# A change to a kernel

A Trainium2 kernel in Tile. Each change is traced through the code before it is run; then its result is given, and at the end why.

## The inputs

From the reference program:

~~~python
D_MODEL = 2048
BATCH = 1
SEQ = 256
DEPTH = 1
CHUNK = 64
Q_BLOCK = 128
N_MEM = 256
HG_HEADS = 16
HG_KDIM = 128
HG_VDIM = D_MODEL // HG_HEADS
HG_K = HG_HEADS * HG_KDIM
HG_V = HG_HEADS * HG_VDIM
MLA_HEADS = 16
Q_LORA = 512
KV_LORA = 512
QK_NOPE = 128
QK_ROPE = 64
V_HEAD = 128
MLA_QK = QK_NOPE + QK_ROPE
MLA_V = MLA_HEADS * V_HEAD
ROPE_THETA = 10000.0
XA_HEADS = 4
XA_HEAD_DIM = 128
XA_WIDTH = XA_HEADS * XA_HEAD_DIM
D_FF = 5632
FFN_RESIDUAL_WEIGHT = 0.5
EPS = 1e-6
IN_SPLITS = (HG_K, HG_K, HG_V, HG_V, Q_LORA, KV_LORA, QK_ROPE, D_MODEL, D_MODEL)
IN_DIM = HG_K + HG_K + HG_V + HG_V + Q_LORA + KV_LORA + QK_ROPE + D_MODEL + D_MODEL
kernel_name = 'hybrid_hgrn2_mla_macaron_sandwich_memory_block'
~~~

The reference program's inputs, by name, type and shape:

~~~text
x: float32 [1, 256, 2048]
mem: float32 [1, 256, 2048]
positions: int32 [1, 256]
hgrn_lb_logits: float32 [2, 2048]
ffn1_pre_g: float32 [1, 2048]
ffn1_w_gate: float32 [1, 2048, 5632]
ffn1_w_up: float32 [1, 2048, 5632]
ffn1_w_down: float32 [1, 5632, 2048]
ffn1_post_g: float32 [1, 2048]
mix_pre_g: float32 [1, 2048]
w_in: float32 [1, 2048, 13376]
hg_norm_g: float32 [1, 2048]
mla_q_norm_g: float32 [1, 512]
mla_w_q_up: float32 [1, 512, 3072]
mla_kv_norm_g: float32 [1, 512]
mla_w_kv_up: float32 [1, 512, 4096]
w_branch_a: float32 [1, 2048, 2048]
w_branch_b: float32 [1, 2048, 2048]
w_out: float32 [1, 2048, 2048]
mix_post_g: float32 [1, 2048]
xa_pre_g: float32 [1, 2048]
xa_mem_g: float32 [1, 2048]
xa_w_q: float32 [1, 2048, 512]
xa_w_k: float32 [1, 2048, 512]
xa_w_v: float32 [1, 2048, 512]
xa_w_o: float32 [1, 512, 2048]
xa_post_g: float32 [1, 2048]
ffn2_pre_g: float32 [1, 2048]
ffn2_w_gate: float32 [1, 2048, 5632]
ffn2_w_up: float32 [1, 2048, 5632]
ffn2_w_down: float32 [1, 5632, 2048]
ffn2_post_g: float32 [1, 2048]
~~~

## The kernel

This version passes the check below.

~~~python
import math
from contextlib import ExitStack
import concourse.bass as bass
import concourse.tile as tile
from concourse import mybir
from concourse._compat import with_exitstack
from concourse.masks import make_identity
F32 = mybir.dt.float32
F32R = mybir.dt.float32r
BF16 = mybir.dt.bfloat16
I32 = mybir.dt.int32
U8 = mybir.dt.uint8
AF = mybir.ActivationFunctionType
ALU = mybir.AluOpType
AX = mybir.AxisListType
P = 128
D = 2048
T = 256
KC = D // P
DFF = 5632
EPS = 1e-6
NBLK = DFF // 256
SEG = ((0, 12), (12, 22))
NEG = -1.0e30
SKEW = 2
HOLD = 1
TAIL = 5
WARM = 12
GCOL = {"ffn1": 0, "mix": 16, "xa": 32, "mem": 48, "ffn2": 64, "qn": 80, "kvn": 84, "hg": 88, "lb0": 104, "lb1": 120}
NGC = 136
GROW = {"ffn1": 0, "mix": 1, "xa": 2, "ffn2": 3}
class Layer:
    def __init__(self, ctx, tc, A):
        self.tc, self.nc, self.A = tc, tc.nc, A
        nc = self.nc
        ep = lambda name, bufs, **k: ctx.enter_context(tc.tile_pool(name=name, bufs=bufs, **k))
        self.cst = ep("cst", 1)
        self.small = ep("small", 4)
        self.wraw = ep("wraw", 4)
        self.wsp = ep("wsp", 3)
        self.xp = ep("xp", 4)
        self.hp = ep("hp", 4)
        self.sl = ep("sl", 1)
        self.t2 = ep("t2", 4)
        self.jk = ep("jk", 1)
        self.gb = ep("gb", 2)
        self.pg = ep("pg", 4, space=bass.MemoryType.PSUM)
        self.pm = ep("pm", 4, space=bass.MemoryType.PSUM)
        self.n = 0
        self.plan, self.at, self.ready = [], 0, 0
        self.spare = {}
        self.last_mm = None
        self.q = []
        self.pending = []
        self.later = []
        self.ident = self.cst.tile([P, P], F32, name="ident")
        make_identity(nc, self.ident)
        self.gc = self.cst.tile([P, NGC], F32, name="gc")
        nc.gpsimd.dma_start(out=self.gc, in_=A["gcol"])
    def nm(self, s):
        self.n += 1
        return f"{s}_{self.n}"
    SLOTS = {"A": 8, "B": 6, "G": 4, "C": 5}
    def slot(self, tag, s="s", dt=F32):
        return self.sl.tile([P, 1024], dt, name=self.nm(s), tag=tag, bufs=self.SLOTS[tag])
    def tmp(self, s="t", dt=F32):
        return self.t2.tile([P, 512], dt, name=self.nm(s), tag="t")
    def tmu(self, s):
        return self.t2.tile([P, 512], F32, name=self.nm(s), tag="u", bufs=3)
    def sm(self, n, s="m"):
        return self.small.tile([P, n], F32, name=self.nm(s), tag=f"sm{n}", bufs=8)
    def bank(self, s="pm"):
        return self.pm.tile([P, 512], F32, name=self.nm(s), tag="m")
    def feed(self, ahead):
        nc = self.nc
        while self.ready < min(self.at + ahead, len(self.plan)):
            src = self.plan[self.ready]
            spare = self.ready in self.spare
            n = src.shape[-1]
            raw = self.wraw.tile([P, n], F32, name=self.nm("raw"), tag="raw")
            nc.sync.dma_start(out=raw, in_=src)
            if spare:
                hi, lo = self.slot(self.spare[self.ready], "whi", F32R), self.slot(self.spare[self.ready], "wlo", F32R)
            else:
                hi = self.wsp.tile([P, n], F32R, name=self.nm("whi"), tag="whi")
                lo = self.wsp.tile([P, n], F32R, name=self.nm("wlo"), tag="wlo")
            self.last_hi = nc.scalar.activation(hi, raw, AF.Copy)
            nc.vector.tensor_tensor(lo, raw, hi.bitcast(F32), ALU.subtract)
            self.q.append((hi, lo))
            self.ready += 1
    def weights(self, behind=False):
        with self.tc.high_priority(), self.tc.issue_after(self.last_lo.ins) if behind else ExitStack():
            self.feed(1)
        self.at += 1
        return self.q.pop(0)
    def gemm(self, act, k0, k1, name="g", head=0, tail=0, warm=0):
        nc = self.nc
        ps = [self.pg.tile([P, 512], F32, name=self.nm(name), tag="g") for _ in range(2)]
        if warm:
            self.keep_warm(ps[1], warm)
        n = (k1 - k0) // 2
        groups = ([range(head)] if head else []) + [range(i, i + 1) for i in range(head, n - tail)] + ([range(n - tail, n)] if tail else [])
        for grp in groups:
            if grp[0] >= head and (grp[0] - head) % 2 == 0:
                self.settle(1)
            w = [self.weights(self.pending and grp[0] > head) for _ in grp]
            if self.later and self.later[0][0] <= self.at:
                with self.tc.issue_after(self.last_hi.ins):
                    self.later.pop(0)[1]()
            ks = [k0 + 2 * t + c for t in grp for c in range(2)]
            order = [(k, m) for k in ks for m in range(2)] if len(ks) == 2 else [(k, m) for m in range(2) for k in ks]
            for k, m in order:
                wh, wl = w[(k - ks[0]) // 2]
                c = slice(512 * ((k - k0) % 2), 512 * ((k - k0) % 2) + 512)
                ah, al = act(k, m)
                nc.tensor.matmul(ps[m], lhsT=ah, rhs=wh[:, c], start=(k == k0), stop=False)
                nc.tensor.matmul(ps[m], lhsT=ah, rhs=wl[:, c], start=False, stop=False)
                self.last_mm = nc.tensor.matmul(ps[m], lhsT=al, rhs=wh[:, c], start=False, stop=(k == k1 - 1))
        self.settle()
        return ps
    def keep_warm(self, ps, n):
        with self.tc.issue_after(self.last_mm.ins) if self.last_mm else ExitStack():
            for _ in range(n):
                self.nc.tensor.matmul(ps[:, :P], lhsT=self.ident, rhs=self.ident, start=True, stop=True)
    def rstd(self, ss, n, width):
        v = self.nc.vector
        a, y, t = self.sm(n, "ra"), self.sm(n, "ry"), self.sm(n, "rt")
        v.tensor_scalar(a, ss, 1.0 / width, EPS, ALU.mult, ALU.add)
        v.tensor_scalar(y.bitcast(I32), a.bitcast(I32), -0.5, 1597463007.0, ALU.mult, ALU.add)
        v.tensor_scalar(a, a, -0.5, None, ALU.mult)
        for i in range(3):
            if n == 1:
                v.scalar_tensor_tensor(t, y, a, y, ALU.mult, ALU.mult)
            else:
                v.tensor_tensor(t, y, y, ALU.mult)
                v.tensor_tensor(t, t, a, ALU.mult)
            v.scalar_tensor_tensor(y, t, 1.5, y, ALU.add, ALU.mult)
        return y
    def rstd_tile(self, ss, m, width):
        s = self.sm(1, "s1")
        self.nc.vector.tensor_reduce(s, ss[:, 4 * m : 4 * m + 4], axis=AX.X, op=ALU.add)
        return self.rstd(s, 1, width)
    def part_split(self, hi, lo, ps, scale=None):
        nc = self.nc
        if scale is not None:
            nc.scalar.activation(hi, ps, AF.Copy, scale=scale)
            nc.vector.scalar_tensor_tensor(lo, ps, scale, hi.bitcast(F32), ALU.mult, ALU.subtract)
        else:
            nc.scalar.activation(hi, ps, AF.Copy)
            nc.vector.tensor_tensor(lo, ps, hi.bitcast(F32), ALU.subtract)
    def gain_split(self, hi, lo, pieces):
        nc = self.nc
        for o, ps, g in pieces:
            ins = nc.scalar.activation(hi[:, o], ps, AF.Identity, scale=self.gc[:, g : g + 1])
        for o, ps, g in pieces:
            self.last_lo = nc.vector.scalar_tensor_tensor(lo[:, o], ps, self.gc[:, g : g + 1], hi[:, o].bitcast(F32), ALU.mult, ALU.subtract)
        return ins
    def turn(self, h, hi, lo):
        nc = self.nc
        b, o = self.tmp("hb"), self.tmp("hT")
        nc.vector.transpose(b, h)
        bv = b.rearrange("p (m c q t) -> p m c q t", m=2, c=2, q=4)
        ov = o.rearrange("p (c m x t) -> p m c x t", c=2, m=2, x=4)
        def strips(x):
            for q in range(4):
                nc.scalar.activation(ov[32 * q : 32 * q + 32, :, :, x, :], bv[32 * x : 32 * x + 32, :, :, q, :], AF.Copy)
        self.defer([lambda x=x: strips(x) for x in range(4)] + [lambda: self.part_split(hi, lo, o)])
    def defer(self, jobs):
        self.later += [(self.at + 3, f) for f in jobs]
    def turn_heads(self, ps, r, name, swap):
        nc = self.nc
        o = self.slot("A", name)
        ov = o.rearrange("p (c m x t) -> p m c x t", c=4, m=2, x=4)
        def strips(b, m, half):
            bv = b.rearrange("p (c q t) -> p c q t", c=4, q=4)
            for x in (2 * half, 2 * half + 1):
                for q in range(4):
                    to, src = ov[32 * q : 32 * q + 32, m, :, x, :], bv[32 * x : 32 * x + 32, :, q, :]
                    if (x + q) % 2 == 0:
                        nc.scalar.activation(to, src, AF.Copy)
                    else:
                        nc.vector.tensor_copy(to, src)
        for m in range(2):
            a, b = self.tmu("ta"), self.tmu("tb")
            nc.scalar.activation(a, ps[m], AF.Identity, scale=r[m])
            nc.vector.transpose(b, a)
            self.defer([lambda b=b, m=(1 - m if swap else m), x=x: strips(b, m, x) for x in range(2)])
        return o
    def block_T(self, hi, lo, x, gcols=None, scale=None):
        for half in range(2):
            ps = self.bank("pT")
            for c in range(2):
                for m in range(2):
                    self.nc.tensor.transpose(
                        ps[:, c * 256 + m * P : c * 256 + m * P + P],
                        x[:, m * 512 + (2 * half + c) * P : m * 512 + (2 * half + c + 1) * P],
                        self.ident,
                    )
            if gcols is None:
                s = slice(512 * half, 512 * half + 512)
                self.part_split(hi[:, s], lo[:, s], ps, scale=scale)
            else:
                k = 2 * half
                ins = self.gain_split(hi, lo, [(slice(256 * (k + c), 256 * (k + c) + 256), ps[:, 256 * c : 256 * c + 256], gcols + k + c) for c in range(2)])
        return ins if gcols is not None else None
    def sumsq(self, ss_col, src, scale=1.0):
        junk = self.jk.tile([P, 512], BF16, name=self.nm("sq"), tag="jk")
        self.nc.scalar.activation(junk[:, : src.shape[-1]], src, AF.Square, scale=scale, accum_out=ss_col)
    def step(self, xs, which, ys=None, post=None):
        nc = self.nc
        hi = [self.hp.tile([P, 1024], F32R, name=self.nm("hh"), tag="hh") for _ in range(4)]
        lo = [self.hp.tile([P, 1024], F32R, name=self.nm("hl"), tag="hl") for _ in range(4)]
        ss = self.sm(8, "ss")
        def add(j, m, a, b):
            if ys is not None:
                v = slice(m * 512 + a, m * 512 + b)
                nc.vector.scalar_tensor_tensor(xs[j][:, v], ys[j][:, v], post[m][0], xs[j][:, v], ALU.mult, ALU.add)
        g0 = GCOL[which]
        for m in range(2):
            for half in range(2):
                add(0, m, 256 * half, 256 * half + 256)
                ps = self.bank("pT")
                for c in range(2):
                    a = m * 512 + (2 * half + c) * P
                    nc.tensor.transpose(ps[:, c * P : c * P + P], xs[0][:, a : a + P], self.ident)
                self.gain_split(hi[0], lo[0], [(slice((2 * half + c) * 256 + m * P, (2 * half + c) * 256 + m * P + P), ps[:, c * P : c * P + P], g0 + 2 * half + c) for c in range(2)])
        first, r, after, los = self.last_lo, [], [], {}
        def block(j):
            with self.tc.issue_after((los[1] if j == 3 else first).ins):
                for m in range(2):
                    if j == 3 and post is not None:
                        post[m][1]()
                    add(j, m, 0, 512)
                last = self.block_T(hi[j], lo[j], xs[j], gcols=g0 + 4 * j)
                los[j] = self.last_lo
                if j == HOLD:
                    after.append(last)
        def factors():
            with self.tc.issue_after(after[0].ins):
                for j in range(4):
                    for m in range(2):
                        self.sumsq(ss[:, m * 4 + j : m * 4 + j + 1], xs[j][:, m * 512 : m * 512 + 512])
            r.extend(self.rstd_tile(ss, m, D) for m in range(2))
        self.pending = [lambda j=j: block(j) for j in range(1, 4)] + [factors]
        return hi, lo, r
    def settle(self, n=4):
        for f in self.pending[:n]:
            f()
        self.pending = self.pending[n:]
    def load_gain(self, which, j):
        g = self.gb.tile([P, 512], F32, name=self.nm("gb"), tag="gb")
        self.nc.gpsimd.dma_start(out=g, in_=self.A["grow"][GROW[which] : GROW[which] + 1, 512 * j : 512 * j + 512].to_broadcast([P, 512]))
        return g
    def postnorm_block(self, j, m, g, y, src, ss, weight):
        self.sumsq(ss[:, m * 4 + j : m * 4 + j + 1], src)
        gain = lambda: self.nc.vector.scalar_tensor_tensor(y, src, weight, g, ALU.mult, ALU.mult)
        if j < 3:
            return gain()
        return self.rstd_tile(ss, m, D), gain
    def ffn(self, st, which, aside=None):
        nc = self.nc
        act, r = self.halves(st[0], st[1]), st[2]
        ys = [None] * 4
        ss, ry = self.sm(8, "ssy"), []
        for si, (b0, b1) in enumerate(SEG):
            quads = []
            for b in range(b0, b1):
                ps = self.gemm(act, 0, KC, "gu", head=SKEW if b == 0 else 0, warm=WARM if b == 0 else 0)
                if (b - b0) % 2 == 0:
                    tag = "A" if len(quads) < 4 else "B"
                    hi, lo = self.slot(tag, "fh", F32R), self.slot(tag, "fl", F32R)
                    quads.append((hi, lo))
                if b == 0 and aside:
                    with self.tc.issue_after(self.last_lo.ins):
                        aside()
                h = self.tmp("h")
                for m in range(2):
                    sg = self.tmu("sg")
                    nc.scalar.activation(sg[:, :256], ps[m][:, :256], AF.Silu, scale=r[m])
                    nc.vector.scalar_tensor_tensor(h[:, m * 256 : m * 256 + 256], ps[m][:, 256:], r[m], sg[:, :256], ALU.mult, ALU.mult)
                s = slice(512 * ((b - b0) % 2), 512 * ((b - b0) % 2) + 512)
                self.turn(h, hi[:, s], lo[:, s])
            fa = self.halves([q[0] for q in quads], [q[1] for q in quads])
            for j in range(4):
                ps = self.gemm(fa, 0, 2 * (b1 - b0), "dn", tail=TAIL if si == 1 and j == 3 else 0)
                if si == 0:
                    ys[j] = self.slot("G", "y")
                    for m in range(2):
                        nc.scalar.activation(ys[j][:, m * 512 : m * 512 + 512], ps[m], AF.Copy)
                else:
                    g = self.load_gain(which, j)
                    for m in range(2):
                        yv = ys[j][:, m * 512 : m * 512 + 512]
                        nc.vector.tensor_tensor(yv, ps[m], yv, ALU.add)
                        ry.append(self.postnorm_block(j, m, g, yv, yv, ss, 0.5))
        return ys, ry[-2:]
    def plan_ffn(self, which):
        gu, dn = self.A[which + "_gu"], self.A[which + "_dn"]
        for b0, b1 in SEG:
            self.plan += [gu[b, t] for b in range(b0, b1) for t in range(KC // 2)]
            self.plan += [dn[j, t] for j in range(4) for t in range(b0, b1)]
        n = len(self.plan)
        self.spare.update({n - 1 - i: "C" if i < 2 else "B" for i in range(4)})
    def load_x(self):
        xs = []
        for j in range(4):
            x = self.xp.tile([P, 1024], F32, name=self.nm("x"), tag="x")
            for m in range(2):
                with self.tc.high_priority():
                    self.nc.sync.dma_start(out=x[:, m * 512 : m * 512 + 512], in_=self.A["x"][m * P : m * P + P, 512 * j : 512 * j + 512])
            xs.append(x)
            with self.tc.high_priority():
                self.feed(2 * j + 2)
        return xs
    def finish(self, xs, ys, post, out):
        for m in range(2):
            for j in range(4):
                if j == 3:
                    post[m][1]()
                s = slice(m * 512, m * 512 + 512)
                self.nc.vector.scalar_tensor_tensor(ys[j][:, s], ys[j][:, s], post[m][0], xs[j][:, s], ALU.mult, ALU.add)
                eng = self.nc.sync if j % 2 == 0 else self.nc.scalar
                eng.dma_start(out=out[m * P : m * P + P, 512 * j : 512 * j + 512], in_=ys[j][:, s])
    def gemm_T(self, act, nk, name="gt"):
        nc = self.nc
        ps = [self.pg.tile([P, 512], F32, name=self.nm(name), tag="g") for _ in range(2)]
        for k in range(nk):
            if k % 2 == 0:
                wh, wl = self.weights()
            ah, al = act(k)
            for f in range(4):
                c = slice(512 * (k % 2) + f * P, 512 * (k % 2) + f * P + P)
                o = ps[f // 2][:, (f % 2) * 256 : (f % 2) * 256 + 256]
                first, last = k == 0 and f % 2 == 0, k == nk - 1 and f % 2 == 1
                nc.tensor.matmul(o, lhsT=wh[:, c], rhs=ah, start=first, stop=False)
                nc.tensor.matmul(o, lhsT=wh[:, c], rhs=al, start=False, stop=False)
                nc.tensor.matmul(o, lhsT=wl[:, c], rhs=ah, start=False, stop=last)
        return ps
    @staticmethod
    def whole(hi, lo):
        return lambda k: (hi[k // 4][:, (k % 4) * 256 : (k % 4) * 256 + 256], lo[k // 4][:, (k % 4) * 256 : (k % 4) * 256 + 256])
    @staticmethod
    def halves(hi, lo):
        return lambda k, m: (
            hi[k // 4][:, (k % 4) * 256 + m * P : (k % 4) * 256 + m * P + P],
            lo[k // 4][:, (k % 4) * 256 + m * P : (k % 4) * 256 + m * P + P],
        )
    def mixer_consts(self):
        nc, v, c = self.nc, self.nc.vector, self.cst
        self.lmask = c.tile([P, 12 * 64], U8, name="lmask")
        for i in range(2):
            lm = self.tmp("lm")
            nc.gpsimd.dma_start(out=lm[:, : 6 * 64], in_=self.A["lmask"][:, 384 * i : 384 * i + 384])
            v.tensor_copy(self.lmask[:, 384 * i : 384 * i + 384], lm[:, : 6 * 64])
        self.cut = c.tile([P, 256], F32, name="cut")
        nc.gpsimd.memset(self.cut, 1.0)
        for i in range(4):
            nc.gpsimd.memset(self.cut[:, 64 * i : 64 * i + 1], 0.0)
        self.amask = c.tile([P, 384], F32, name="amask")
        nc.gpsimd.memset(self.amask, 0.0)
        nc.gpsimd.memset(self.amask[0:64, 64:128], NEG)
        nc.gpsimd.memset(self.amask[0:64, 320:384], NEG)
        x0 = self.gc[:, GCOL["lb0"] : GCOL["lb0"] + 16]
        x1 = self.gc[:, GCOL["lb1"] : GCOL["lb1"] + 16]
        self.la, self.lc = c.tile([P, 16], F32, name="la"), c.tile([P, 16], F32, name="lc")
        m, e0, e1 = (c.tile([P, 16], F32, name=n) for n in ("lbm", "lbe0", "lbe1"))
        v.tensor_tensor(m, x0, x1, ALU.max)
        v.tensor_tensor(self.la, x0, m, ALU.subtract)
        v.tensor_tensor(self.lc, x1, m, ALU.subtract)
        nc.scalar.activation(e0, self.la, AF.Exp)
        nc.scalar.activation(e1, self.lc, AF.Exp)
        v.tensor_tensor(e0, e0, e1, ALU.add)
        nc.scalar.activation(e1, e0, AF.Ln)
        v.tensor_tensor(self.la, self.la, e1, ALU.subtract)
        v.tensor_tensor(self.lc, self.lc, e1, ALU.subtract)
        self.lca = c.tile([P, 16], F32, name="lca")
        v.tensor_tensor(self.lca, self.lc, self.la, ALU.subtract)
        pi = c.tile([P, 2], I32, name="posi")
        nc.gpsimd.dma_start(out=pi, in_=self.A["pos"])
        pf = c.tile([P, 2], F32, name="posf")
        v.tensor_copy(pf, pi)
        fr = c.tile([P, 32], F32, name="freq")
        nc.gpsimd.dma_start(out=fr, in_=self.A["invf"].to_broadcast([P, 32]))
        wk = self.tmp("ang")
        ang, n, tail, w = (wk[:, 64 * i : 64 * i + 64] for i in range(4))
        for m_ in range(2):
            v.tensor_scalar(ang[:, 32 * m_ : 32 * m_ + 32], fr, pf[:, m_ : m_ + 1], None, ALU.mult)
        magic = 12582912.0
        def parts(x, bits, count):
            out = []
            for _ in range(count):
                e = math.floor(math.log2(abs(x)))
                q = 2.0 ** (e - bits + 1)
                pz = math.floor(x / q) * q
                out.append(pz)
                x -= pz
            return out
        big = 2 * math.pi * 4096
        v.tensor_scalar(n, ang, 1.0 / big, magic, ALU.mult, ALU.add)
        v.tensor_scalar(n, n, -magic, None, ALU.add)
        bp = parts(big, 7, 5)
        for p_ in bp[:3]:
            v.scalar_tensor_tensor(ang, n, -p_, ang, ALU.mult, ALU.add)
        v.tensor_scalar(tail, n, -bp[3], None, ALU.mult)
        v.scalar_tensor_tensor(tail, n, -bp[4], tail, ALU.mult, ALU.add)
        v.tensor_scalar(n, ang, 1.0 / (2 * math.pi), magic, ALU.mult, ALU.add)
        v.tensor_scalar(n, n, -magic, None, ALU.add)
        sp = parts(2 * math.pi, 11, 4)
        for p_ in sp[:2]:
            v.scalar_tensor_tensor(ang, n, -p_, ang, ALU.mult, ALU.add)
        v.tensor_tensor(ang, ang, tail, ALU.add)
        for p_ in sp[2:]:
            v.scalar_tensor_tensor(ang, n, -p_, ang, ALU.mult, ALU.add)
        lim = 3.1415925
        self.sin2, self.cos2 = c.tile([P, 2, 64], F32, name="sin2"), c.tile([P, 2, 64], F32, name="cos2")
        for k, dst in ((0, self.sin2), (1, self.cos2)):
            if k == 1:
                v.tensor_scalar(ang, ang, math.pi / 2, None, ALU.add)
            v.tensor_scalar(w, ang, math.pi, None, ALU.is_gt)
            v.scalar_tensor_tensor(ang, w, -2 * math.pi, ang, ALU.mult, ALU.add)
            v.tensor_scalar(w, ang, -math.pi, None, ALU.is_lt)
            v.scalar_tensor_tensor(ang, w, 2 * math.pi, ang, ALU.mult, ALU.add)
            v.tensor_scalar(w, ang, lim, -lim, ALU.min, ALU.max)
            for h in range(2):
                nc.scalar.activation(dst[:, :, 32 * h : 32 * h + 32], w.rearrange("p (m f) -> p m f", m=2), AF.Sin)
    def rotary(self, out, src, m, nh):
        v = self.nc.vector
        a, b = self.tmp("ra"), self.tmp("rb")
        av, bv = (t[:, : nh * 64].rearrange("p (h d) -> p h d", d=64) for t in (a, b))
        cb = self.cos2[:, m : m + 1, :].to_broadcast([P, nh, 64])
        sb = self.sin2[:, m : m + 1, :].to_broadcast([P, nh, 64])
        v.tensor_tensor(av, src, cb, ALU.mult)
        v.tensor_tensor(bv, src, sb, ALU.mult)
        v.tensor_tensor(out[:, :, 0:32], av[:, :, 0:32], bv[:, :, 32:64], ALU.subtract)
        v.tensor_tensor(out[:, :, 32:64], av[:, :, 32:64], bv[:, :, 0:32], ALU.add)
    def latent(self, ps, r, gkey):
        nc = self.nc
        c, ss = self.slot("C", "c"), self.sm(2, "ss")
        for m in range(2):
            nc.scalar.activation(c[:, m * 512 : m * 512 + 512], ps[m], AF.Identity, scale=r[m])
            self.sumsq(ss[:, m : m + 1], ps[m], scale=r[m])
        r2 = self.rstd(ss, 2, 512)
        for m in range(2):
            nc.vector.tensor_scalar(c[:, m * 512 : m * 512 + 512], c[:, m * 512 : m * 512 + 512], r2[:, m : m + 1], None, ALU.mult)
        hi, lo = self.slot("B", "ch", F32R), self.slot("B", "cl", F32R)
        self.block_T(hi, lo, c, gcols=GCOL[gkey])
        return [hi], [lo]
    def key_pe(self, act, r):
        nc = self.nc
        ps = self.bank("kpe")
        wh, wl = self.weights()
        for k in range(KC):
            ah, al = act(k)
            c = slice(64 * k, 64 * k + 64)
            nc.tensor.matmul(ps[:64, :256], lhsT=wh[:, c], rhs=ah, start=(k == 0), stop=False)
            nc.tensor.matmul(ps[:64, :256], lhsT=wh[:, c], rhs=al, start=False, stop=False)
            nc.tensor.matmul(ps[:64, :256], lhsT=wl[:, c], rhs=ah, start=False, stop=(k == KC - 1))
        kt = self.tmp("kt")
        nc.vector.tensor_copy(kt[:64, :256], ps[:64, :256])
        pk = self.bank("pk")
        for m in range(2):
            nc.tensor.transpose(pk[:, m * 64 : m * 64 + 64], kt[:64, m * P : m * P + P], self.ident[:64, :64])
        kr = self.tmp("kr")
        k2 = self.tmp("k2")
        for m in range(2):
            nc.scalar.activation(kr[:, m * 64 : m * 64 + 64], pk[:, m * 64 : m * 64 + 64], AF.Identity, scale=r[m])
            for h in range(2):
                o = k2[:, m * P + h * 64 : m * P + h * 64 + 64].rearrange("p (h d) -> p h d", h=1)
                self.rotary(o, kr[:, m * 64 : m * 64 + 64].rearrange("p (h d) -> p h d", h=1), m, 1)
        pt = self.bank("pT")
        for m in range(2):
            nc.tensor.transpose(pt[:, m * P : m * P + P], k2[:, m * P : m * P + P], self.ident)
        self.kpeT = self.cst.tile([P, 512], F32, name="kpeT")
        nc.gpsimd.memset(self.kpeT, 0.0)
        for h in range(2):
            nc.vector.tensor_copy(self.kpeT[64 * h : 64 * h + 64, 256 * h : 256 * h + 256], pt[64 * h : 64 * h + 64, :256])
    def query_pe(self, ps):
        nc = self.nc
        out = self.slot("B", "qpeT")
        rot = [self.tmp("qr") for _ in range(2)]
        for m in range(2):
            self.rotary(rot[m].rearrange("p (h d) -> p h d", d=64), ps[m].rearrange("p (h d) -> p h d", d=64), m, 8)
        for half in range(2):
            pt = self.bank("pT")
            for c in range(2):
                for m in range(2):
                    nc.tensor.transpose(pt[:, c * 256 + m * P : c * 256 + m * P + P], rot[m][:, (2 * half + c) * P : (2 * half + c + 1) * P], self.ident)
            nc.scalar.activation(out[:, 512 * half : 512 * half + 512], pt, AF.Copy)
        return out
    def copies(self, ps, engine, tag="C"):
        out = self.slot(tag, "cp")
        for i in range(2):
            if engine == 0:
                self.nc.scalar.activation(out[:, 512 * i : 512 * i + 512], ps[i], AF.Copy)
            else:
                self.nc.vector.tensor_copy(out[:, 512 * i : 512 * i + 512], ps[i])
        return out
    def attend(self, g, qn, kn, qpe, value):
        nc = self.nc
        scale = 192.0 ** -0.5
        probs = []
        for h in range(4):
            c = 256 * h
            kc = 256 * (h % 2)
            pc = 256 * ((4 * g + h) // 2 % 4)
            ps = self.bank("sc")
            for m, n0 in ((0, 0), (1, P)):
                w = P + P * m
                o = ps[:, n0 : n0 + w]
                nc.tensor.matmul(o, lhsT=qn[:, c + m * P : c + m * P + P], rhs=kn[:, c : c + w], start=True, stop=False)
                nc.tensor.matmul(o, lhsT=qpe[:, pc + m * P : pc + m * P + P], rhs=self.kpeT[:, kc : kc + w], start=False, stop=True)
            s = self.tmp("s")
            nc.vector.scalar_tensor_tensor(s[:, :384], ps[:, :384], scale, self.amask, ALU.mult, ALU.add)
            mx, sums = self.sm(2, "mx"), self.sm(2, "su")
            for m, n0 in ((0, 0), (1, P)):
                nc.vector.tensor_reduce(mx[:, m : m + 1], s[:, n0 : n0 + P + P * m], axis=AX.X, op=ALU.max)
            nc.vector.tensor_scalar(mx, mx, -1.0, None, ALU.mult)
            for m, n0 in ((0, 0), (1, P)):
                sv = s[:, n0 : n0 + P + P * m]
                nc.scalar.activation(sv, sv, AF.Exp, bias=mx[:, m : m + 1], accum_out=sums[:, m : m + 1])
            nc.vector.reciprocal(sums, sums)
            for m, n0 in ((0, 0), (1, P)):
                sv = s[:, n0 : n0 + P + P * m]
                nc.vector.tensor_scalar(sv, sv, sums[:, m : m + 1], None, ALU.mult)
            probs.append(s)
        v = value()
        pts = []
        for h in range(4):
            pts.append(self.tmp("pT"))
            pt = self.bank("pT")
            for i in range(3):
                nc.tensor.transpose(pt[:, i * P : i * P + P], probs[h][:, i * P : i * P + P], self.ident)
            nc.scalar.activation(pts[h][:, :384], pt[:, :384], AF.Copy)
        hi, lo = self.slot("A", "obh", F32R), self.slot("A", "obl", F32R)
        for hp in range(2):
            po = self.bank("po")
            for hh in range(2):
                h = 2 * hp + hh
                o = po[:, hh * 256 : hh * 256 + 256]
                nc.tensor.matmul(o, lhsT=v[:, h * P : h * P + P], rhs=pts[h][:, 0:256], start=True, stop=False)
                nc.tensor.matmul(o[:, P:], lhsT=v[:, 512 + h * P : 512 + h * P + P], rhs=pts[h][:, 256:384], start=False, stop=True)
            self.part_split(hi[:, 512 * hp : 512 * hp + 512], lo[:, 512 * hp : 512 * hp + 512], po)
        return hi, lo
    def hgrn_units(self, g, act, r):
        nc = self.nc
        q = self.turn_heads(self.gemm(act, 0, KC, "hq"), r, "q", True)
        ps = self.gemm(act, 0, KC, "og")
        og = self.slot("A", "og")
        for m in range(2):
            nc.scalar.activation(og[:, m * 512 : m * 512 + 512], ps[m], AF.Identity, scale=r[m])
        f = self.turn_heads(self.gemm(act, 0, KC, "hf"), r, "f", False)
        ps = self.gemm(act, 0, KC, "hv")
        v = self.slot("A", "v")
        for m in range(2):
            nc.scalar.activation(v[:, m * 512 : m * 512 + 512], ps[m], AF.Identity, scale=r[m])
        nc.scalar.activation(q, q, AF.Silu)
        nc.scalar.activation(og, og, AF.Silu)
        return q, f, v, og
    def hgrn(self, g, q, f, v, og):
        nc, V, S = self.nc, self.nc.vector, self.nc.scalar
        h4 = lambda t: t.rearrange("p (h t) -> p h t", h=4)
        heads = [(slice(256 * h, 256 * h + 256), slice(4 * g + h, 4 * g + h + 1)) for h in range(4)]
        t1, t2 = self.slot("C", "t1"), self.slot("C", "t2")
        S.activation(t1, f, AF.Abs)
        pre = self.tc.keep_in_program_order(S.preload_act_table_set("natural_log_exp_and_others"))
        with self.tc.issue_after(pre.ins):
            S.activation(t1, t1, AF.Exp, scale=-1.0)
        S.activation(t1, t1, AF.Ln, bias=1.0)
        V.scalar_tensor_tensor(t1, f, 0.0, t1, ALU.min, ALU.subtract)
        for c, h in heads:
            S.activation(t2[:, c], t1[:, c], AF.Abs, bias=self.lca[:, h])
        S.activation(t2, t2, AF.Exp, scale=-1.0)
        S.activation(t2, t2, AF.Ln, bias=1.0)
        V.tensor_tensor(f, t1, f, ALU.subtract)
        for c, h in heads:
            V.tensor_scalar(t1[:, c], t1[:, c], self.lc[:, h], self.la[:, h], ALU.add, ALU.max)
        e = self.slot("C", "e")
        for c, h in heads:
            S.activation(e[:, c], f[:, c], AF.Exp, bias=self.lc[:, h])
        V.tensor_tensor(t1, t1, t2, ALU.add)
        b = self.slot("C", "b")
        for c, h in heads:
            V.tensor_tensor_scan(b[:, c], self.cut, t1[:, c], 0.0, ALU.mult, ALU.add)
        for c, h in heads:
            V.scalar_tensor_tensor(f[:, c], f[:, c], self.lc[:, h], b[:, c], ALU.add, ALU.subtract)
        sc = self.slot("C", "sc")
        for half in range(2):
            ps = self.bank("dg")
            for j in range(4):
                c = slice(512 * half + j * P, 512 * half + j * P + P)
                cq = slice(512 * half + (j ^ 1) * P, 512 * half + (j ^ 1) * P + P)
                nc.tensor.matmul(ps[:, j * P : j * P + P], lhsT=e[:, c], rhs=q[:, cq], start=True, stop=True)
            V.tensor_tensor(
                sc[:, 512 * half : 512 * half + 512].rearrange("p (j t) -> p j t", j=4),
                ps.rearrange("p (j t) -> p j t", j=4),
                self.ident.rearrange("p (o t) -> p o t", o=1).to_broadcast([P, 4, P]),
                ALU.mult,
            )
        for li, B in enumerate((1, 2, 4, 8, 16, 32, 64)):
            n = 64 // B
            pair = lambda t: t.rearrange("p (h x n w b) -> p h x n w b", h=4, x=2, w=2, b=B)
            flat = lambda t: t.rearrange("p (n w b) -> p n w b", w=2, b=B)
            bv, qv = pair(b), flat(q)
            k1, kq = e, self.slot("C", "e")
            ev, kv = pair(kq), flat(kq)
            if B == 1:
                for x in range(2):
                    S.activation(ev[:, :, x, :, 1, :], pair(t1)[:, :, 1 - x, :, 1, :], AF.Exp)
                S.activation(kv[:, :, 0, :], flat(k1)[:, :, 0, :], AF.Copy)
            else:
                ref = flat(b)[:, :, 0, B - 1 : B].to_broadcast([P, 512 // B, B])
                V.tensor_tensor(kv[:, :, 0, :], flat(f)[:, :, 0, :], ref, ALU.add)
                if B < 64:
                    for x in range(2):
                        V.tensor_tensor(
                            ev[:, :, x, :, 1, :], bv[:, :, 1 - x, :, 1, :],
                            bv[:, :, 1 - x, :, 0, B - 1 : B].to_broadcast([P, 4, n, B]), ALU.subtract,
                        )
                    S.activation(kq, kq, AF.Exp)
                else:
                    S.activation(kv[:, :, 0, :], kv[:, :, 0, :], AF.Exp)
                    for x in range(2):
                        S.activation(ev[:, :, x, :, 1, :], bv[:, :, 1 - x, :, 1, :], AF.Exp)
            V.tensor_tensor(kv[:, :, 1, :], kv[:, :, 1, :], qv[:, :, 1, :], ALU.mult)
            ps = self.bank("lv")
            for h in range(4):
                c = 256 * h
                nc.tensor.matmul(ps[:, h * P : h * P + P], lhsT=kq[:, c : c + P], rhs=kq[:, c + P : c + 2 * P], start=True, stop=True)
            pv = ps.rearrange("p (h n w b) -> p h n w b", h=4, w=2, b=B)
            if B < 64:
                for x in range(2):
                    c0 = 128 * li + 64 * x
                    mk = self.lmask[:, c0 : c0 + 64].rearrange("p (n b) -> p n b", b=B).unsqueeze(1).to_broadcast([P, 4, n, B])
                    V.copy_predicated(pair(sc)[:, :, x, :, 1 - x, :], mk, pv[:, :, :, 1 - x, :])
            else:
                S.activation(pair(sc)[0:64, :, 0, 0, 1, :], pv[0:64, :, 0, 1, :], AF.Copy)
                S.activation(pair(sc)[64:128, :, 1, 0, 0, :], pv[64:128, :, 0, 0, :], AF.Copy)
        scB = self.tmp("scB")
        pt = self.bank("pT")
        for h in range(4):
            nc.tensor.transpose(pt[:, h * P : h * P + P], sc[:, (2 * h + 1) * P : (2 * h + 2) * P], self.ident)
        S.activation(scB, pt, AF.Copy)
        c4 = lambda t: t.rearrange("p (h c t) -> p h c t", h=4, c=4)
        e = self.slot("C", "e")
        ev, bv, fv = c4(e), c4(b), c4(f)
        last = lambda c: bv[:, :, c, 63:64]
        l01 = self.sm(4, "l01")
        V.tensor_tensor(l01.unsqueeze(2), last(0), last(1), ALU.add)
        V.tensor_tensor(ev[:, :, 0, :], fv[:, :, 0, :], l01.unsqueeze(2).to_broadcast([P, 4, 64]), ALU.add)
        V.tensor_tensor(ev[:, :, 1, :], fv[:, :, 1, :], last(1).to_broadcast([P, 4, 64]), ALU.add)
        V.tensor_copy(ev[:, :, 2, :], bv[:, :, 2, :])
        V.tensor_tensor(ev[:, :, 3, :], bv[:, :, 3, :], last(2).to_broadcast([P, 4, 64]), ALU.add)
        S.activation(e, e, AF.Exp)
        qx, sx = self.tmp("qx"), self.tmp("sx")
        V.tensor_tensor(qx.rearrange("p (h t) -> p h t", h=4), h4(q)[:, :, :P], h4(e)[:, :, P:], ALU.mult)
        ps = self.bank("lx")
        for h in range(4):
            nc.tensor.matmul(ps[:, h * P : h * P + P], lhsT=e[:, 256 * h : 256 * h + P], rhs=qx[:, h * P : h * P + P], start=True, stop=True)
        S.activation(sx, ps, AF.Copy)
        po = [self.bank("o") for _ in range(2)]
        ss = self.sm(8, "sso")
        for m in range(2):
            for h in range(4):
                o = po[m][:, h * P : h * P + P]
                c = slice(h * P, h * P + P)
                nc.tensor.matmul(o, lhsT=scB[:, c] if m else sc[:, 2 * h * P : 2 * h * P + P], rhs=v[:, m * 512 + h * P : m * 512 + h * P + P], start=True, stop=(m == 0))
                if m == 1:
                    nc.tensor.matmul(o, lhsT=sx[:, c], rhs=v[:, c], start=False, stop=True)
            for h in range(4):
                self.sumsq(ss[:, 4 * m + h : 4 * m + h + 1], po[m][:, h * P : h * P + P])
        ro = self.rstd(ss, 8, P)
        on = self.slot("C", "on")
        for m in range(2):
            for h in range(4):
                c = slice(m * 512 + h * P, m * 512 + h * P + P)
                S.activation(on[:, c], po[m][:, h * P : h * P + P], AF.Identity, scale=ro[:, 4 * m + h : 4 * m + h + 1])
        V.tensor_tensor(on, on, og, ALU.mult)
        tag = "B" if g < 3 else "C"
        hi, lo = self.slot(tag, "oah", F32R), self.slot(tag, "oal", F32R)
        self.block_T(hi, lo, on, gcols=GCOL["hg"] + 4 * g)
        return hi, lo
    def gate(self, act, rh, tag):
        ps = self.gemm(act, 0, KC, "gate")
        o = self.slot(tag, "gt")
        for m in range(2):
            self.nc.scalar.activation(o[:, m * 512 : m * 512 + 512], ps[m], AF.Tanh, scale=rh[:, m : m + 1])
        return o
    def mixer(self, st):
        nc, V = self.nc, self.nc.vector
        hh, hl, r = st
        act, actT = self.halves(hh, hl), self.whole(hh, hl)
        cqT = self.latent(self.gemm(act, 0, KC, "cq", head=SKEW, warm=WARM), r, "qn")
        ckT = self.latent(self.gemm(act, 0, KC, "ck"), r, "kvn")
        rh = self.sm(2, "rh")
        for m in range(2):
            V.tensor_scalar(rh[:, m : m + 1], r[m], 0.5, None, ALU.mult)
        qpe = [self.query_pe(self.gemm(self.halves(*cqT), 0, 4, "qr")) for _ in range(2)]
        self.key_pe(actT, r)
        ob = []
        for g in range(4):
            qn = self.copies(self.gemm_T(self.whole(*cqT), 4, "qn"), 0)
            kn = self.copies(self.gemm_T(self.whole(*ckT), 4, "kn"), 1)
            value = lambda: self.copies(self.gemm(self.halves(*ckT), 0, 4, "vv"), 0, "G")
            ob.append(self.attend(g, qn, kn, qpe[g // 2], value))
        gb = [self.gate(act, rh, "G") for _ in range(4)]
        oa = []
        ys = gb
        oba = self.halves([o[0] for o in ob], [o[1] for o in ob])
        for j in range(4):
            ps = self.gemm(oba, 0, KC, "bb")
            for m in range(2):
                s = slice(m * 512, m * 512 + 512)
                V.scalar_tensor_tensor(gb[j][:, s], gb[j][:, s], 1.0, ps[m], ALU.add, ALU.mult)
        for g in range(4):
            gr = self.hgrn_units(g, act, r)
            oa.append(self.hgrn(g, *gr))
        ga = [self.gate(act, rh, "A") for _ in range(4)]
        oaa = self.halves([o[0] for o in oa], [o[1] for o in oa])
        hi = [self.hp.tile([P, 1024], F32R, name=self.nm("yh"), tag="hh") for _ in range(4)]
        lo = [self.hp.tile([P, 1024], F32R, name=self.nm("yl"), tag="hl") for _ in range(4)]
        for j in range(4):
            ps = self.gemm(oaa, 0, KC, "ba")
            for m in range(2):
                s = slice(m * 512, m * 512 + 512)
                V.scalar_tensor_tensor(ga[j][:, s], ga[j][:, s], 1.0, ps[m], ALU.add, ALU.mult)
                V.tensor_tensor(ys[j][:, s], ys[j][:, s], ga[j][:, s], ALU.add)
            self.block_T(hi[j], lo[j], ys[j], scale=0.5)
        mT = self.memory()
        return self.project(self.halves(hi, lo), KC, "mix"), mT
    def project(self, act, nk, which):
        ss, ry, ys = self.sm(8, "ssy"), [], []
        for j in range(4):
            ps = self.gemm(act, 0, nk, "wo", tail=min(SKEW, nk // 2) if j == 3 else 0)
            y = self.slot("G", "yo")
            g = self.load_gain(which, j)
            for m in range(2):
                ry.append(self.postnorm_block(j, m, g, y[:, m * 512 : m * 512 + 512], ps[m], ss, 1.0))
            ys.append(y)
        return ys, ry[-2:]
    def plan_mixer(self):
        A = self.A
        win = lambda u: [A["win"][u, t] for t in range(KC // 2)]
        pl = win(16) + win(17)
        short = lambda k, j: [A[k][j, t] for t in range(2)]
        pl += short("qup_r", 0) + short("qup_r", 1) + [A["wkpe"]]
        for g in range(4):
            pl += short("qup_n", g) + short("kup", g) + short("vup", g)
        for j in range(4):
            pl += win(22 + j)
        group = lambda g: win(g) + win(12 + g) + win(4 + g) + win(8 + g)
        full = lambda k: [A[k][j, t] for j in range(4) for t in range(KC // 2)]
        pl += full("wbb") + group(0) + group(1) + group(2) + group(3)
        for j in range(4):
            pl += win(18 + j)
        pl += full("wba") + full("wo")
        self.plan += pl
    def memory(self):
        nc = self.nc
        ms = []
        for j in range(4):
            x = self.slot("B", "mem")
            for m in range(2):
                nc.sync.dma_start(out=x[:, m * 512 : m * 512 + 512], in_=self.A["mem"][m * P : m * P + P, 512 * j : 512 * j + 512])
            ms.append(x)
        ss = self.sm(8, "ss")
        for j in range(4):
            for m in range(2):
                self.sumsq(ss[:, m * 4 + j : m * 4 + j + 1], ms[j][:, m * 512 : m * 512 + 512])
        s2 = self.sm(2, "s2")
        nc.vector.tensor_reduce(s2, ss.rearrange("p (m j) -> p m j", m=2), axis=AX.X, op=ALU.add)
        r = self.rstd(s2, 2, D)
        hi, lo = [], []
        for j in range(4):
            for m in range(2):
                s = slice(m * 512, m * 512 + 512)
                nc.scalar.activation(ms[j][:, s], ms[j][:, s], AF.Identity, scale=r[:, m : m + 1])
            hi.append(self.slot("A", "mh", F32R))
            lo.append(self.slot("A", "ml", F32R))
            self.block_T(hi[j], lo[j], ms[j], gcols=GCOL["mem"] + 4 * j)
        return hi, lo
    def xattn(self, st, mT):
        nc, V, S = self.nc, self.nc.vector, self.nc.scalar
        self.settle()
        hh, hl, r = st
        scale = 128.0 ** -0.5
        rs, nrs = self.sm(2, "rs"), self.sm(2, "nrs")
        for m in range(2):
            V.tensor_scalar(rs[:, m : m + 1], r[m], scale, None, ALU.mult)
            V.tensor_scalar(nrs[:, m : m + 1], r[m], -scale, None, ALU.mult)
        kT = self.copies(self.gemm_T(self.whole(*mT), KC, "xk"), 1)
        qT = self.copies(self.gemm_T(self.whole(hh, hl), KC, "xq"), 0)
        probs = []
        for h in range(4):
            c = 256 * h
            ps = self.bank("sc")
            for m in range(2):
                nc.tensor.matmul(ps[:, 256 * m : 256 * m + 256], lhsT=qT[:, c + m * P : c + m * P + P], rhs=kT[:, c : c + 256], start=True, stop=True)
            mx, su = self.sm(2, "mx"), self.sm(2, "su")
            V.tensor_reduce(mx, ps.rearrange("p (m k) -> p m k", m=2), axis=AX.X, op=ALU.max)
            V.tensor_tensor(mx, mx, nrs, ALU.mult)
            s = self.tmp("s")
            for m in range(2):
                S.activation(s[:, 256 * m : 256 * m + 256], ps[:, 256 * m : 256 * m + 256], AF.Exp, scale=rs[:, m : m + 1], bias=mx[:, m : m + 1], accum_out=su[:, m : m + 1])
            V.reciprocal(su, su)
            for m in range(2):
                V.tensor_scalar(s[:, 256 * m : 256 * m + 256], s[:, 256 * m : 256 * m + 256], su[:, m : m + 1], None, ALU.mult)
            probs.append(s)
        pts = []
        for h in range(4):
            pts.append(self.tmp("pT"))
            pt = self.bank("pT")
            for kt in range(2):
                for m in range(2):
                    nc.tensor.transpose(pt[:, kt * 256 + m * P : kt * 256 + m * P + P], probs[h][:, m * 256 + kt * P : m * 256 + kt * P + P], self.ident)
            S.activation(pts[h], pt, AF.Copy)
        v = self.copies(self.gemm(self.halves(*mT), 0, KC, "xv"), 0)
        hi, lo = self.slot("B", "xoh", F32R), self.slot("B", "xol", F32R)
        po = [self.bank("po") for _ in range(2)]
        for kt in range(2):
            for h in range(4):
                nc.tensor.matmul(
                    po[h // 2][:, (h % 2) * 256 : (h % 2) * 256 + 256], lhsT=v[:, kt * 512 + h * P : kt * 512 + h * P + P],
                    rhs=pts[h][:, kt * 256 : kt * 256 + 256], start=(kt == 0 and h % 2 == 0), stop=(kt == 1 and h % 2 == 1),
                )
        for hp in range(2):
            self.part_split(hi[:, 512 * hp : 512 * hp + 512], lo[:, 512 * hp : 512 * hp + 512], po[hp])
        return self.project(self.halves([hi], [lo]), 4, "xa")
    def plan_xattn(self):
        A = self.A
        for k in ("xak", "xaq", "xav"):
            self.plan += [A[k][0, t] for t in range(KC // 2)]
        self.plan += [A["xao"][j, t] for j in range(4) for t in range(2)]
        n = len(self.plan)
        self.spare.update({n - 1: "C", n - 2: "C"})
@with_exitstack
def kernel_body(ctx, tc, A, out):
    L = Layer(ctx, tc, A)
    L.plan_ffn("ffn1")
    L.plan_mixer()
    L.plan_xattn()
    L.plan_ffn("ffn2")
    xs = L.load_x()
    y = L.ffn(L.step(xs, "ffn1"), "ffn1", L.mixer_consts)
    y, mT = L.mixer(L.step(xs, "mix", *y))
    y = L.xattn(L.step(xs, "xa", *y), mT)
    y = L.ffn(L.step(xs, "ffn2", *y), "ffn2")
    L.finish(xs, *y, out)
def kernel(**inputs):
    import numpy as np
    import concourse.bacc as bacc
    from concourse.bass_utils import run_bass_kernel_spmd
    get = lambda n: np.asarray(inputs[n])
    w = lambda n: get(n)[0]
    def pack(a):
        k, n = a.shape
        return np.ascontiguousarray(a.reshape(k // 256, 2, P, n // 512, 512).transpose(3, 0, 2, 1, 4)).reshape(n // 512, k // 256, P, 1024)
    def pair(a, b):
        k = a.shape[0]
        return pack(np.concatenate([a.reshape(k, -1, 256), b.reshape(k, -1, 256)], axis=2).reshape(k, -1))
    col = lambda a: a.reshape(-1, P).T
    win = w("w_in")
    ends = np.cumsum([0, 2048, 2048, 2048, 2048, 512, 512, 64, 2048, 2048])
    sec = [win[:, ends[i] : ends[i + 1]] for i in range(9)]
    qup = w("mla_w_q_up").reshape(512, 16, 192)
    kvup = w("mla_w_kv_up").reshape(512, 16, 256)
    lb = get("hgrn_lb_logits")
    freq = np.array(
        [1065353216, 1061157137, 1058010522, 1054337179, 1050798235, 1047712803, 1043732615, 1040747895,
         1036831949, 1033475085, 1030116802, 1026341397, 1023510243, 1019364175, 1016180025, 1012562930,
         1008981770, 1005959600, 1001931932, 998911607, 995049016, 991652109, 988353832, 984533390,
         981668463, 977573004, 974350870, 970790693, 967166816, 964208661, 960132947, 957076594], np.int32,
    ).view(np.float32).reshape(1, 32)
    lmask = np.zeros((P, 6, 2, 64), np.float32)
    for li, B in enumerate((1, 2, 4, 8, 16, 32)):
        for i in range(64):
            blk = i // B
            lmask[blk * 2 * B : blk * 2 * B + B, li, 0, i] = 1
            lmask[blk * 2 * B + B : blk * 2 * B + 2 * B, li, 1, i] = 1
    arrays = {
        "x": get("x")[0],
        "mem": get("mem")[0],
        "pos": get("positions")[0].reshape(2, P).T,
        "invf": freq,
        "lmask": lmask.reshape(P, 768),
        "gcol": np.concatenate(
            [col(w(n)) for n in ("ffn1_pre_g", "mix_pre_g", "xa_pre_g", "xa_mem_g", "ffn2_pre_g", "mla_q_norm_g", "mla_kv_norm_g", "hg_norm_g")]
            + [col(lb[0]), col(lb[1])], axis=1,
        ),
        "grow": np.stack([w(n) for n in ("ffn1_post_g", "mix_post_g", "xa_post_g", "ffn2_post_g")]),
        "ffn1_gu": pair(w("ffn1_w_gate"), w("ffn1_w_up")),
        "ffn1_dn": pack(w("ffn1_w_down")),
        "ffn2_gu": pair(w("ffn2_w_gate"), w("ffn2_w_up")),
        "ffn2_dn": pack(w("ffn2_w_down")),
        "win": np.concatenate([pack(sec[i]) for i in (0, 1, 2, 3, 4, 5, 7, 8)]),
        "wkpe": sec[6].reshape(KC, P, 64).transpose(1, 0, 2).reshape(P, 1024),
        "qup_n": pack(qup[:, :, :128].reshape(512, 2048)),
        "qup_r": pack(qup[:, :, 128:].reshape(512, 1024)),
        "kup": pack(kvup[:, :, :128].reshape(512, 2048)),
        "vup": pack(kvup[:, :, 128:].reshape(512, 2048)),
        "wba": pack(w("w_branch_a")),
        "wbb": pack(w("w_branch_b")),
        "wo": pack(w("w_out")),
        "xaq": pack(w("xa_w_q")),
        "xak": pack(w("xa_w_k")),
        "xav": pack(w("xa_w_v")),
        "xao": pack(w("xa_w_o")),
    }
    nc = bacc.Bacc("TRN2", target_bir_lowering=False, num_devices=1)
    feed, A = {}, {}
    for n, a in arrays.items():
        a = np.ascontiguousarray(a)
        feed[f"in_{n}_dram"] = a
        A[n] = nc.dram_tensor(f"in_{n}_dram", a.shape, mybir.dt.from_np(a.dtype), kind="ExternalInput").ap()
    out = nc.dram_tensor("out_0_dram", (T, D), F32, kind="ExternalOutput").ap()
    with tile.TileContext(nc, schedule_with_timeline_sim=True) as tc:
        kernel_body(tc, A, out)
    res = run_bass_kernel_spmd(nc, [feed], core_ids=[0])
    return res.results[0]["out_0_dram"].reshape(1, T, D)
~~~

## The check

Each version is built for the chip and then run in the instruction-level simulator with its race detector on. The run must end, and the outputs must be finite and agree with the reference within bounds. A version can fail by a data race, a semaphore race, a deadlock, NaN or inf, wrong values, a read of memory that it has not written, or a refusal by the build. The simulator fills memory that was never written with NaN and refuses most reads of bytes that still belong to an earlier tile. Tile gives a tile its slot at its first write; tiles of one tag take their slots in the order in which the code first writes them, while other ready work may be reordered; a deadlock over slots is found when the kernel is built.

## Change 1, to the kernel above

~~~diff
--- before.py
+++ after.py
@@ -41,7 +41,7 @@
         self.xp = ep("xp", 4)
         self.hp = ep("hp", 4)
         self.sl = ep("sl", 1)
-        self.t2 = ep("t2", 4)
+        self.t2 = ep("t2", 3)
         self.jk = ep("jk", 1)
         self.gb = ep("gb", 2)
         self.pg = ep("pg", 4, space=bass.MemoryType.PSUM)
@@ -66,7 +66,7 @@
     def tmp(self, s="t", dt=F32):
         return self.t2.tile([P, 512], dt, name=self.nm(s), tag="t")
     def tmu(self, s):
-        return self.t2.tile([P, 512], F32, name=self.nm(s), tag="u", bufs=3)
+        return self.t2.tile([P, 512], F32, name=self.nm(s), tag="u", bufs=4)
     def sm(self, n, s="m"):
         return self.small.tile([P, n], F32, name=self.nm(s), tag=f"sm{n}", bufs=8)
     def bank(self, s="pm"):
~~~

### Trace

1. The diff has two hunks. The first sets the default of pool `t2` from 4 to 3; this default serves `tmp`, which passes `tag="t"` and no `bufs`, for [128, 512] F32 tiles. The second sets `bufs=4` instead of 3 for tag `"u"`, used by `tmu`. No PSUM bank, index, shape or hand-written semaphore is altered.

2. Space. A slot of either tag is 512 * 4 = 2048 bytes per partition. Tag t goes from 8192 to 6144 bytes and tag u from 6144 to 8192, so the total stays at 14336 bytes. Space is unaffected.

3. Tag u. `tmu` serves `sg` in `ffn` and `ta`/`tb` in `turn_heads`. A fourth slot only relaxes reuse: the four tiles of one `turn_heads` call (a, b for m=0 and m=1) now fit together. Nothing new can block there.

4. Tag t in `mixer_consts`: `lm`, `lm`, then `ang`. Each `lm` is released after its `tensor_copy` into `lmask`. The peak is three at most.

5. Tag t in `ffn`: `h`, then `hb` and `hT` in `turn`. Is the next block's `h` blocked? `defer` stores five jobs at `self.at + 3`. The next gemm has 8 groups (7 for block 1's predecessor case with head=2, which concerns block 0 only), popping one job per group from its third or so onward, so all five are issued before that gemm ends. `h` is released by `nc.vector.transpose(b, h)`. Three slots carry `h`, `hb`, `hT`, and `hb` and `hT` are released by the strips and `part_split`. No cycle.

6. Tag t in `query_pe`: `rotary` first writes `ra0`, `rb0`, then `rot[0]`. For m=1 it needs `ra1`, `rb1`, `rot[1]` while `rot[0]` awaits its transposes. Is this four live tiles? Yes, unless the four transposes of `rot[0]` are placed before those of `rot[1]`. They write disjoint columns of the pT banks; whether such a reorder can come is left open here. With it, `rot[0]` frees its slot. This place is possible rather than certain.

7. Tag t in `key_pe`. First writes in code order: `kt` by `tensor_copy(kt[:64, :256], ...)`, read by two transposes and then free; `kr` by `nc.scalar.activation(kr[:, m * 64 ...])` with m=0; then the first `self.rotary(o, kr..., m, 1)`. The name `k2` is created before the rotary, but the slot comes at the first write. Inside, `v.tensor_tensor(av, src, cb, ...)` writes `ra0`, and `v.tensor_tensor(bv, src, sb, ...)` writes `rb0`. Now kr, ra0 and rb0 hold all three slots.

8. The next line is `v.tensor_tensor(out[:, :, 0:32], av[:, :, 0:32], bv[:, :, 32:64], ALU.subtract)` with `out` in `k2`, its first write. It needs a fourth slot. Can ra0 or rb0 be released? Both are inputs of this instruction and of the following add into `out[:, :, 32:64]`. Can kr be released? It is still read by the rotary of h=1 and by both of m=1; those reads write new `ra`/`rb` tiles, which come after `k2` in the tag's order. Each holder therefore waits on something behind `k2`, and `k2` waits on a holder.

9. Does reordering help, as it might in step 6? No. The inputs of the blocked instruction are themselves two of the holders, and the third holder's remaining readers need slots queued behind it. With four slots kr, ra0, rb0 and k2 fit exactly, and the next `ra` takes ra0's slot after the add.

10. Later places. In `attend`, `s` of h=3 waits for `s0`, freed by the transposes of `probs[0]`, which need no `s3`; `pts[3]` waits for `pts[0]`, freed by the first `po` matmuls. That can resolve. In `xattn`, `pts[3]` waits on the kt=1, h=0 matmul, written after kt=0, h=3, which reads `pts[3]`; the banks differ, so only a reorder resolves it. In `hgrn`, `scB`, `qx`, `sx` fit three.

11. Weighing: the cycle in `key_pe` is certain on every schedule, and the one in `query_pe` is possible and has the same nature. Both are slot waits found while building, before any value is computed. The forecast is a deadlock over tag t.

Verdict before the run: it deadlocks (chance of passing: 3 in 100).

### Result

The version deadlocked.

~~~text
DeadlockException: Deadlock detected!
Tile gb_2646_14424 (needed by I-14425, InstDMACopy from kernel.py::252) is waiting for a slot of tag 'gb' of pool 'gb' (bufs=2); all of that tag's slots are held by gb_2586_14114, gb_2616_14269.
Tile qr_1172_6443 (needed by I-6454, InstTensorTensor from kernel.py::434) is waiting for a slot of tag 't' of pool 't2' (bufs=3); all of that tag's slots are held by qr_1171_6442, ra_1175_6450, rb_1176_6451.
Tile vv_1357_7384 (needed by I-7392, InstMatmult from kernel.py::116) is waiting for a slot of tag 'g' of pool 'pg' (bufs=4); all of that tag's slots are held by kn_1332_7251, kn_1333_7252, qr_1179_6468, qr_1180_6469.
Tile cp_1340_7313 (needed by I-7314, InstTensorCopy from kernel.py::496) is waiting for a slot of tag 'C' of pool 'sl' (bufs=5); all of that tag's slots are held by cp_1221_6690, cp_1230_6755, cp_1276_6969, cp_1285_7034, cp_1331_7248.
Tile whi_1381_7469 (needed by I-7471, InstActivation from kernel.py::87) is waiting for a slot of tag 'whi' of pool 'wsp' (bufs=3); all of that tag's slots are held by whi_1198_6536, whi_1360_7388, whi_1363_7406.
Tile raw_1414_7665 (needed by I-7666, InstDMACopy from kernel.py::81) is waiting for a slot of tag 'raw' of pool 'wraw' (bufs=4); all of that tag's slots are held by raw_1380_7467, raw_1383_7497, raw_1389_7532, raw_1392_7562.
If the tiles on a line above must be live at the same time, raise bufs= for their tag or give some of them another tag.
  line 915, in kernel: with tile.TileContext(nc, schedule_with_timeline_sim=True) as tc:
~~~

## Trying a fix

Step 6 found this fault. `qr_1172` is `rot[1]`; the holders `qr_1171`, `ra_1175` and `rb_1176` are `rot[0]` and the m=1 scratch pair. Its hoped-for reorder did not come. Steps 7 to 10 list other four-tile uses, mended too by tag u's four slots.

~~~diff
--- before.py
+++ after.py
@@ -426,5 +426,5 @@
     def rotary(self, out, src, m, nh):
         v = self.nc.vector
-        a, b = self.tmp("ra"), self.tmp("rb")
+        a, b = self.tmu("ra"), self.tmu("rb")
         av, bv = (t[:, : nh * 64].rearrange("p (h d) -> p h d", d=64) for t in (a, b))
         cb = self.cos2[:, m : m + 1, :].to_broadcast([P, nh, 64])
@@ -510,5 +510,5 @@
                 nc.tensor.matmul(o, lhsT=qn[:, c + m * P : c + m * P + P], rhs=kn[:, c : c + w], start=True, stop=False)
                 nc.tensor.matmul(o, lhsT=qpe[:, pc + m * P : pc + m * P + P], rhs=self.kpeT[:, kc : kc + w], start=False, stop=True)
-            s = self.tmp("s")
+            s = self.tmu("s")
             nc.vector.scalar_tensor_tensor(s[:, :384], ps[:, :384], scale, self.amask, ALU.mult, ALU.add)
             mx, sums = self.sm(2, "mx"), self.sm(2, "su")
@@ -527,5 +527,5 @@
         pts = []
         for h in range(4):
-            pts.append(self.tmp("pT"))
+            pts.append(self.tmu("pT"))
             pt = self.bank("pT")
             for i in range(3):
@@ -799,5 +799,5 @@
             V.tensor_reduce(mx, ps.rearrange("p (m k) -> p m k", m=2), axis=AX.X, op=ALU.max)
             V.tensor_tensor(mx, mx, nrs, ALU.mult)
-            s = self.tmp("s")
+            s = self.tmu("s")
             for m in range(2):
                 S.activation(s[:, 256 * m : 256 * m + 256], ps[:, 256 * m : 256 * m + 256], AF.Exp, scale=rs[:, m : m + 1], bias=mx[:, m : m + 1], accum_out=su[:, m : m + 1])
@@ -808,5 +808,5 @@
         pts = []
         for h in range(4):
-            pts.append(self.tmp("pT"))
+            pts.append(self.tmu("pT"))
             pt = self.bank("pT")
             for kt in range(2):
~~~

Tag t then holds only `rot[0]` and `rot[1]` in `query_pe`, and `kt`, `kr`, `k2` in `key_pe`. The scratch pair uses two of tag u's four slots. `s` and `pts` get the four slots they had before the change, and `sg`, `ta`, `tb` belong to other phases. Space stays at 14336 bytes for both tags. The remaining risk is a hidden wait over tag t in `ffn` or `hgrn`. Chance of passing: 93 in 100.

The patched version passed the check.

The run confirms that no slot wait or other fault is left for the check; the patched version was not run on a chip. The patch cures the fault and keeps both hunks of the change. It gives up tag t's slots for the scratch pair, `s` and `pts`, which now share tag u. The four hunks in `attend` and `xattn` were not tested apart from the `rotary` hunk, so their need is not proven.

## Why change 1 failed

The deciding rule is in the message: a tile waits for a slot of its tag until a holder is released. Two holders are inputs of the blocked instruction itself, and the third, `rot[0]`, is live until its c=1 transposes, which in each `pT` bank are written after the c=0 transpose of `rot[1]`; TensorE instructions that write one bank of one tile keep that order. The same lines stand in the passing kernel, where `ep("t2", 4)` gave exactly the fourth slot.

On a chip. The build stops while the instructions are being ordered, so no program exists and nothing reaches a chip.

The trace in hindsight. The kind of fault and the tag were right, but the place ranked first was not the one reported. Step 6 counted the four tiles correctly, then closed with "possible rather than certain" on a guess about reordering. Step 11 repeats "the one in `query_pe` is possible". The result settles that doubt: the reorder did not happen.

The `key_pe` cycle of steps 7 to 9 recounts correctly to four live tiles, but comes later in the code and is not named by the message: it was not run on its own. The patched version lacks it, since the scratch pair is in tag u there. The reorders that step 10 leans on for `attend` and `xattn` remain not run with three slots, because the patched version gives `s` and `pts` four.

To carry over. When a shared tag loses a slot, count at each first write the tile being written, the inputs of that instruction in the same tag, and every other earlier tile of the tag whose last access, read or write, is written later. A count above the number of slots marks a place to examine; it is a deadlock only if no holder can be released before the blocked tile is written. Do not discount a place because a reorder might free a slot when the freeing instructions stand among ones that need the blocked tile.
